# A change to a kernel

A Trainium2 kernel in raw Bass. Each change is traced through the code before it is run; then its result is given, and at the end why.

## The inputs

From the reference program:

~~~python
D_MODEL = 1024
BATCH = 1
SEQ = 1024
DEPTH = 1
GLA_HEADS = 4
GLA_DK = 64
GLA_DV = 128
GLA_RANK = 16
GLA_TAU = 16.0
GLA_CHUNK = 16
DIFF_HEADS = 4
DIFF_DH = 64
DIFF_DV = 2 * DIFF_DH
Q_BLOCK = 128
ALIBI_MAX_BIAS = 8.0
D_FF = 2816
EPS = 1e-6
N_BRANCH = 2
N_MOD = 9
GLA_KW = GLA_HEADS * GLA_DK
GLA_VW = GLA_HEADS * GLA_DV
DIFF_QW = DIFF_HEADS * 2 * DIFF_DH
DIFF_VW = DIFF_HEADS * DIFF_DV
IN_SIZES = (GLA_KW, GLA_KW, GLA_VW, GLA_VW, GLA_RANK, DIFF_QW, DIFF_QW, DIFF_VW, N_BRANCH * D_MODEL)
IN_COLS = GLA_KW * 2 + GLA_VW * 2 + GLA_RANK + DIFF_QW * 2 + DIFF_VW + N_BRANCH * D_MODEL
kernel_name = "hybrid_gla_diffattn_macaron_adaln"
_drawn_inputs = setup_inputs
def setup_inputs(seed: int = 0) -> dict:
    key = jax.random.key(seed)
    ks = jax.random.split(key, 24)
    L, D = DEPTH, D_MODEL
    nrm = jax.random.normal
    def gain(k, n):
        return 1.0 + 0.02 * nrm(k, (L, n), jnp.float32)
    return {
        "x": nrm(ks[0], (BATCH, SEQ, D), jnp.float32),
        "c": nrm(ks[1], (BATCH, D), jnp.float32),
        "w_ada": nrm(ks[2], (L, D, N_MOD * D), jnp.float32) * (0.5 * D ** -0.5),
        "b_ada": 0.02 * nrm(ks[3], (L, N_MOD * D), jnp.float32),
        "ffn1_norm": gain(ks[4], D),
        "ffn1_w_in": nrm(ks[5], (L, D, 2 * D_FF), jnp.float32) * D ** -0.5,
        "ffn1_w_out": nrm(ks[6], (L, D_FF, D), jnp.float32) * D_FF ** -0.5,
        "mix_norm": gain(ks[7], D),
        "w_in": nrm(ks[8], (L, D, IN_COLS), jnp.float32) * D ** -0.5,
        "gla_alpha_w2": nrm(ks[9], (L, GLA_RANK, GLA_KW), jnp.float32) * GLA_RANK ** -0.5,
        "gla_alpha_b": 0.1 * nrm(ks[10], (L, GLA_KW), jnp.float32),
        "gla_head_norm": gain(ks[11], GLA_DV),
        "diff_lq1": 0.1 * nrm(ks[12], (L, DIFF_DH), jnp.float32),
        "diff_lk1": 0.1 * nrm(ks[13], (L, DIFF_DH), jnp.float32),
        "diff_lq2": 0.1 * nrm(ks[14], (L, DIFF_DH), jnp.float32),
        "diff_lk2": 0.1 * nrm(ks[15], (L, DIFF_DH), jnp.float32),
        "diff_head_norm": gain(ks[16], DIFF_DV),
        "w_branch_a": nrm(ks[17], (L, GLA_VW, D), jnp.float32) * GLA_VW ** -0.5,
        "w_branch_b": nrm(ks[18], (L, DIFF_VW, D), jnp.float32) * DIFF_VW ** -0.5,
        "w_out": nrm(ks[19], (L, D, D), jnp.float32) * D ** -0.5,
        "ffn2_norm": gain(ks[20], D),
        "ffn2_w_in": nrm(ks[21], (L, D, 2 * D_FF), jnp.float32) * D ** -0.5,
        "ffn2_w_out": nrm(ks[22], (L, D_FF, D), jnp.float32) * D_FF ** -0.5,
        "final_norm": 1.0 + 0.02 * nrm(ks[23], (D,), jnp.float32),
    }
def setup_inputs(seed=0):
    import zlib
    import numpy as np
    out = dict(_drawn_inputs(seed))
    spreads = {}
    factors = {'b_ada': 2.951,
     'ffn1_norm': 8.0,
     'mix_norm': 8.0,
     'gla_alpha_b': 8.0,
     'gla_head_norm': 23.342,
     'diff_lq1': 7.387,
     'diff_lk1': 3.125,
     'diff_lq2': 64.0,
     'diff_lk2': 6.233,
     'diff_head_norm': 64.0,
     'ffn2_norm': 30.442,
     'final_norm': 8.42}
    for name, (base, spread) in spreads.items():
        noise = np.random.default_rng([zlib.crc32(name.encode()), seed]).standard_normal(out[name].shape)
        drawn = base * np.exp(spread * noise) if base else spread * noise
        out[name] = __import__('jax').numpy.asarray(drawn.astype(out[name].dtype))
    for name, factor in factors.items():
        out[name] = (out[name] * factor).astype(out[name].dtype)
    return out
~~~

## The kernel

This version passes the check below. Parts that the changes do not touch are left out, as marked.

~~~python
import numpy as np
import concourse.bass as bass
from concourse import mybir
from contextlib import ExitStack
import itertools
F32 = mybir.dt.float32
F32R = mybir.dt.float32r
I32 = mybir.dt.int32
ALU = mybir.AluOpType
ACT = mybir.ActivationFunctionType
AX = mybir.AxisListType
P = 128
D = 1024
S = 1024
KT = D // P
TT = S // P
HALF = S // 2
D_FF = 2816
FT = D_FF // P
PAIRS = FT // 2
# ... lines 21 to 27 left out
DOWN_STEPS = 7 * PAIRS
FFN_HS = 8 + TILE_HS + DOWN_STEPS
GLA_H, GLA_DK, GLA_DV, GLA_RANK, GLA_TAU = 4, 64, 128, 16, 16.0
DIFF_H, DIFF_DH, DIFF_DV, ALIBI = 4, 64, 128, 8.0
# ... lines 32 to 60 left out
READS = 4 * 7
# ... lines 62 to 68 left out
def build_program(nc, a, out):
    ctx = ExitStack()
    with ctx:
        def sb(name, shape, dt=F32):
            return ctx.enter_context(nc.sbuf_tensor(name, shape, dt))
        def sem(name):
            return ctx.enter_context(nc.semaphore(name))
        ident = sb("ident", [P, P])
        ones = sb("ones", [P, P])
# ... lines 78 to 81 left out
        gate_c = sb("gate_c", [P, 2, KT])
        dsh = sb("dsh", [P, 2, 4])
        c_act = sb("c_act", [P, KT])
        eps_c = sb("eps_c", [P, 1])
# ... lines 86 to 90 left out
        rs_col = sb("rs_col", [P, 4])
# ... lines 92 to 97 left out
        w_raw = sb("w_raw", [P, SLOTS, D])
        w_hi = sb("w_hi", [P, SLOTS, D], F32R)
        w_lo = sb("w_lo", [P, SLOTS, D], F32R)
        def stage():
            return ExitStack()
        def at(st_, name, shape, dt=F32):
            return st_.enter_context(nc.sbuf_tensor(name, shape, dt))
        FRONT = 18 * 1024
        with stage() as st_:
            at(st_, "pad_pro", [P, FRONT // 4])
            x_tile = [at(st_, f"x_tile{j}", [P, D])[:] for j in range(TT)]
            at(st_, "pad_sq", [P, 32 * 1024 // 4])
            ada_full = at(st_, "ada_full", [P, 2 * KT, D])
        with stage() as st_:
            at(st_, "pad_acc", [P, 10 * 1024 // 4])
            ada_acc01 = [at(st_, f"ada_acc{j}", [P, D])[:] for j in range(2)]
# ... lines 114 to 116 left out
        with stage() as st_:
            root_diag = at(st_, "root_diag", [P, TT, P])
            sq_out = at(st_, "sq_out", [P, D])
        with stage() as st_:
            at(st_, "pad_un", [P, (FRONT + 32 * 1024) // 4])
# ... lines 122 to 125 left out
        with stage() as st_:
# ... lines 127 to 129 left out
            ada_acc = at(st_, "ada_acc", [P, D])
# ... lines 131 to 136 left out
        with stage() as st_:
            at(st_, "pad_x", [P, 8 * 1024 // 4])
            x_op = at(st_, "x_op", [P, 3, 2, HALF], F32R)
# ... lines 140 to 144 left out
            s2_a = at(st_, "s2_a", [P, 5, HALF])
            q01 = at(st_, "q01", [P, PAIRS, HALF])
            q11 = at(st_, "q11", [P, PAIRS, HALF])
            s2_b = at(st_, "s2_b", [P, 4, HALF])
        with stage() as st_:
            at(st_, "pad_diag", [P, 64 * 1024 // 4])
            gain_diag = at(st_, "gain_diag", [P, 4, P])
        with stage() as st_:
            at(st_, "pad_out", [P, FRONT // 4])
            o_tile = [at(st_, f"o_tile{j}", [P, D])[:] for j in range(8)]
        u2_b, u3_b, g0_b, g1_b = [bufs[:, j, :] for j in range(4)]
        mixer_stage = ctx.enter_context(stage())
        def sm(name, shape, dt=F32):
            return at(mixer_stage, name, shape, dt)
        far = sm("far", [P, 9 * S])
        rar = sm("rar", [P, 8 * S], F32R)
        u_hi = sm("u_hi", [P, 2, KT, HALF], F32R)
# ... lines 162 to 167 left out
        rstd = [ffn_rstd, mix_rstd, ffn_rstd, ffn_rstd]
# ... lines 169 to 229 left out
        ps = [ctx.enter_context(nc.psum_tensor(f"ps{i}", [P, HALF], F32)) for i in range(8)]
# ... lines 231 to 234 left out
        vec_t = sem("vec_t")
        vecT_ready = sem("vecT_ready")
        c_ready = sem("c_ready")
        x_in = [sem(f"x_in{j}") for j in range(TT // 2)]
        x_t = sem("x_t")
        h_act = sem("h_act")
# ... lines 241 to 246 stand in the diff
        half_used = sem("half_used")
        dsh_ready = sem("dsh_ready")
        gate_ready = sem("gate_ready")
        hs_high = sem("hs_high")
        hs_ready = sem("hs_ready")
        hs_used = sem("hs_used")
# ... lines 253 to 272 left out
        ln_ready = sem("ln_ready")
# ... lines 274 to 285 left out
        x_ready = sem("x_ready")
        sum_pool = sem("sum_pool")
        sum_dve = sem("sum_dve")
        acc_done = sem("acc_done")
        y_ready = sem("y_ready")
# ... lines 291 to 371 left out
        y_t = sem("y_t")
        o_ready = sem("o_ready")
# ... lines 374 to 376 left out
        block = ctx.enter_context(nc.Block())
# ... lines 378 to 387 left out
        piece_at = {what: n for n, what in enumerate(pieces)}
# ... lines 389 to 399 left out
        ring_at = {what: n for n, what in enumerate(ring)}
        chunk_at = {what: n for n, what in enumerate(w for w in ring if w[0] == "T")}
        pairs = [(hd, i, cc) for hd in range(DIFF_H) for i in range(TT) for cc in range(i // 4 + 1)]
        pair_at = {what: n for n, what in enumerate(pairs)}
# ... lines 404 to 420 left out
        def first_ready(engine, n):
            if n % 2 == 0:
                engine.wait_ge(first_done, n // 2 + 1)
            else:
                engine.wait_ge(unit_done, MB + U_HEAD + n // 2 + 1)
# ... lines 426 to 431 stand in the diff
            else:
                engine.wait_ge(h_act, i // 2 + 1 if i < TT else i - 3)
        def x_group(i):
            return (i // 2, i % 2) if i < 2 * TT else (4 * (i // 8 - 2) + i % 8 // 2, i % 2)
        by_half = [(hf, k) for hf in range(2) for k in range(KT)]
        LATE = KT - SLOTS
        by_product = [(hf, 4 * kg + j) for hf, kg in ((1, 0), (0, 1), (0, 0), (1, 1)) for j in range(4)]
# ... lines 439 to 444 left out
        def added(n):
            return [x for j, x in enumerate(SQUARES[n]) if x[0] in [y[0] for y in SQUARES[n][:j]]]
# ... lines 447 to 454 left out
        def root_place(n, hf):
            return ms_bank(n, hf)[:] if n in (1, 2) else rstd[n][hf]
# ... lines 457 to 464 left out
        def half(hf):
            return slice(hf * HALF, (hf + 1) * HALF)
        def tile(t):
            return slice(t * P, (t + 1) * P)
# ... lines 469 to 475 left out
        def k_products(eng, t, c, levels):
            for l in levels:
                e = first_halves(ed[c][:, l * P:(l + 1) * P], l)
                mult = eng.tensor_tensor(e, e, first_halves(gk[c][:, tile(t)], l), ALU.mult)
            return mult
# ... lines 481 to 490 left out
        def down_hs(f, n):
            return f * FFN_HS + 8 + TILE_HS + n
# ... lines 493 to 501 left out
        def hs_place(n):
            r = ring_of(n)
            return w_hi[:, r // 2, hs_cols(r)], w_lo[:, r // 2, hs_cols(r)]
        def wa_count(n):
            return n // FFN_HS * (TILE_HS + DOWN_STEPS) + n % FFN_HS - 8 + 1
        def down_bank(p):
            return 0 if p % 2 else 4
# ... lines 509 to 527 left out
        def weight_sum(engine, f, n, odd):
# ... lines 529 to 533 left out
            if which in (Q_S3, Q_S4):
                engine.wait_ge(hs_ready, down_hs(f, k if which == Q_S3 else PAIRS + k) + 1)
# ... lines 536 to 542 left out
            elif which == Q_S1:
                engine.tensor_tensor(q2, q2, q3, ALU.add).then_inc(done, 1)
# ... lines 545 to 753 left out
        def _(pool):
# ... lines 755 to 820 left out
            def adds(n, first=0, last=2 * KT):
                for hf, k in SQUARES[n][first:last]:
                    if k == 0:
                        continue
                    pool.wait_ge(sq_ready, sq_count(n, hf, k))
                    c = add_count(n, hf, k)
                    if k >= 2:
                        pool.wait_ge(sq_used, c - 1)
                    nc.gpsimd.tensor_tensor(rstd[n][hf], rstd[n][hf], sq_b[n][c % 2], ALU.add).then_inc(sq_used, 1)
# ... lines 830 to 952 left out
        def _(act):
# ... lines 954 to 958 left out
            def squares(n, first, last):
                for hf, k in SQUARES[n][first:last]:
                    h_final(n, hf, k)
                    out_ = rstd[n][hf]
                    if (hf, k) in added(n):
                        c = add_count(n, hf, k)
                        if c > 2:
                            act.wait_ge(sq_used, c - 2)
                        out_ = sq_b[n][c % 2]
                    nc.scalar.activation(out_, h[:, k, half(hf)], ACT.Square).then_inc(sq_ready, 1)
            def root(n, hf):
                act.wait_ge(ms_done, 2 * n + hf - 1)
                nc.scalar.activation(root_place(n, hf), ms_bank(n, hf)[:], ACT.Ln, bias=eps_c[:, 0:1],
                                     scale=1.0 / D).then_inc(ln_ready, 1)
                act.wait_ge(ln_ready, 2 * n + hf + 1)
                nc.scalar.activation(root_place(n, hf), root_place(n, hf), ACT.Exp,
                                     scale=-0.5).then_inc(rstd_ready, 1)
# ... lines 976 to 1137 left out
            def mixer():
# ... lines 1139 to 1178 left out
                def gla_rms(t):
                    n = piece_at["ms", t]
                    act.wait_ge(piece_ready, n + 1)
                    nc.scalar.activation(og_rs, ps[4 + n % 2][:], ACT.Ln, bias=eps_c[:, 0:1],
                                         scale=1.0 / GLA_DV).then_inc(piece_used, 1)
# ... lines 1184 to 1243 left out
                def rms_b(hd, hf):
                    n = 2 * hd + hf
                    act.wait_ge(obsq_ready, 4 * n + 4)
                    nc.scalar.activation(ssq[:], ssq[:], ACT.Ln, bias=eps_c[:, 0:1],
                                         scale=1.0 / DIFF_DV).then_inc(bln_ready, 1)
                    act.wait_ge(bln_ready, n + 1)
                    nc.scalar.activation(ssq[:], ssq[:], ACT.Exp, scale=-0.5).then_inc(brs_ready, 1)
# ... lines 1251 to 1257 left out
                def divide(hd, i):
                    act.wait_ge(comb_ready, TT * hd + i + 1)
                    x = sc_b[i % 2][0][:, 0:(i + 1) * P]
                    nc.scalar.activation(x, x, ACT.Copy, scale=rec[:, i % 2, 0:1]).then_inc(a_ready, 1)
# ... lines 1262 to 1356 left out
            def x_copy(i):
                t, kg = x_group(i)
                tokens = slice(t % 4 * P, (t % 4 + 1) * P)
                out_ = h[:, 4 * kg:4 * kg + 4, tile(t)] if i < 2 * TT else unf[:, t // 4 + 2 * kg, :, tokens]
# ... lines 1361 to 1363 left out
            def x_root(hf):
                tokens = slice(4 * hf, 4 * hf + 4)
                act.wait_ge(sq_ready, 8 * hf + 8)
                nc.scalar.activation(x_rs[:, tokens], x_ss[:, tokens], ACT.Ln, bias=eps_c[:, 0:1],
                                     scale=1.0 / D).then_inc(ln_ready, 1)
                act.wait_ge(ln_ready, hf + 1)
                nc.scalar.activation(x_rs[:, tokens], x_rs[:, tokens], ACT.Exp, scale=-0.5).then_inc(rstd_ready, 1)
            def first_norm():
                act.wait_ge(scale_ready, 1)
                act.wait_ge(h_act, 4 * TT - 4)
                for hf, k in by_half:
                    j = piece(0, hf, k)
                    un = un_place(0, hf, k)
                    if k % 2:
                        nc.scalar.activation(un, un, ACT.Identity, bias=mod[:, k:k + 1],
                                             scale=scale_c[:, 0, k:k + 1]).then_inc(un2_ready, 1)
# ... lines 1380 to 1406 left out
            mixer()
            nc.scalar.preload_act_table_set("natural_log_exp_and_others")
            first_root(2, 0, 14)
            classic_high(1, 0)
            norm(2)
# ... lines 1412 to 1423 stand in the diff
            for j in range(4):
                act.wait_ge(y_t, 8 + j + 1)
                nc.scalar.activation(o_tile[4 + j][:, half(0)], ps[j][:], ACT.Copy,
                                     scale=rs_col[:, j:j + 1]).then_inc(o_ready, 1)
            act.wait_ge(o_ready, 12)
            act.dma_start(out[0][(TT - 1) * P:S, half(0)], o_tile[TT - 1][:, half(0)]).then_inc(o_stored, 16)
        @block.vector
        def _(dve):
            def chunk(m):
                acc = acc_of(m)
                for k in range(KT):
                    piece_ = ada_full[:, KT * m + k, :]
                    dve.wait_ge(ada_in[m * KT // 2 + k // 2], 32)
                    if k == 0:
                        nc.vector.tensor_scalar(acc, piece_, c_act[:, 0:1], None, ALU.mult).then_inc(ada_used, 1)
                    else:
                        dve.wait_ge(ada_used, KT * m + k)
                        nc.vector.scalar_tensor_tensor(acc, piece_, c_act[:, k:k + 1], acc,
                                                       ALU.mult, ALU.add).then_inc(ada_used, 1)
            def ada_piece(m, q):
# ... lines 1444 to 1447 left out
                if q < 2:
                    if not (isinstance(m, int) and m == 2):
                        dve.wait_ge(ada_sum, m)
                    nc.vector.tensor_scalar(acc, ada_half[:, c, :], c_act[:, 0:1], None,
                                            ALU.mult).then_inc(half_used, 1)
                else:
                    dve.wait_ge(half_used, i - 1)
                    nc.vector.scalar_tensor_tensor(acc, ada_half[:, c, :], c_act[:, k:k + 1],
                                                   acc, ALU.mult, ALU.add).then_inc(half_used, 1)
            def chunk_out(m):
                dve.wait_ge(ada_sum, m + 1)
                nc.vector.tensor_tensor(mod[:, bass.ds(m * KT, KT)], sum_cols(m), vecT[:, bass.ds(m * KT, KT)],
                                        ALU.add).then_inc(mod_ready, 1)
            def scale(n, g):
                m = 3 * n + 1
                dve.wait_ge(mod_ready, m + 1)
                nc.vector.scalar_tensor_tensor(scale_c[:, n, :], mod[:, m * KT:(m + 1) * KT], 1.0, fm(g),
                                               ALU.add, ALU.mult).then_inc(scale_ready, 1)
            def out_residual(m, hf):
# ... lines 1467 to 1470 left out
                nc.vector.scalar_tensor_tensor(h[:, m, half(hf)], ps[2 * ((m + 1) % 4) + hf][:],
                                               mod[:, 5 * KT + m:5 * KT + m + 1], h[:, m, half(hf)],
                                               ALU.mult, ALU.add).then_inc(res_ready, 1)
            def un_of(n, i):
# ... lines 1475 to 1480 left out
                nc.vector.scalar_tensor_tensor(un_place(n, hf, k), root_place(n, hf), scale_c[:, n, k:k + 1],
                                               h[:, k, half(hf)], ALU.mult, ALU.mult).then_inc(un_ready, 1)
            def low_of(n, i):
# ... lines 1484 to 1486 left out
                nc.vector.scalar_tensor_tensor(lo, un_place(n, hf, k), mod[:, 3 * n * KT + k:3 * n * KT + k + 1],
                                               hi.bitcast(F32), ALU.add, ALU.subtract).then_inc(ulo_dve, 1)
            def norm(n, first=0):
                dve.wait_ge(scale_ready, n + 1)
                for i in range(first, 2 * KT + 1):
# ... lines 1492 to 1499 left out
            def first_norm():
                dve.wait_ge(scale_ready, 1)
                dve.wait_ge(h_act, 20)
                for i in range(0, 2 * KT + 2, 2):
                    if i == KT:
                        dve.wait_ge(h_act, 28)
                    if i < 2 * KT:
                        hf, k = by_half[i]
                        un = un_place(0, hf, k)
                        nc.vector.tensor_scalar(un, un, scale_c[:, 0, k:k + 1], mod[:, k:k + 1], ALU.mult,
                                                ALU.add).then_inc(un_ready, 2)
# ... lines 1511 to 1529 left out
            def adds(n, first, last):
                for hf, k in added(n)[first:last]:
                    c = add_count(n, hf, k)
                    dve.wait_ge(sq_ready, sq_count(n, hf, k))
                    if c > 1:
                        dve.wait_ge(sq_used, c - 1)
                    nc.vector.tensor_tensor(rstd[n][hf], rstd[n][hf], sq_b[n][c % 2], ALU.add).then_inc(sq_used, 1)
            def final_gain(k):
                return vecT[:, ROWS["final_norm"][0] + k:ROWS["final_norm"][0] + k + 1]
            def final_y(k):
                nc.vector.scalar_tensor_tensor(h[:, k, half(0)], h[:, k, half(0)], final_gain(k), rstd[3][0],
                                               ALU.mult, ALU.mult).then_inc(y_ready, 1)
# ... lines 1542 to 1545 left out
            def token_sums(q):
# ... lines 1547 to 1551 left out
                for i in range(3):
# ... lines 1553 to 1569 left out
                    nc.vector.scalar_tensor_tensor(u11, u11, shift, u00, ALU.add, ALU.subtract).then_inc(t_dve, 1)
# ... lines 1571 to 1577 left out
            def classic_prod(f, t, hf):
# ... lines 1579 to 1581 left out
                else:
                    dve.wait_ge(hs_used, f * FFN_HS + 4 * t + 4)
                g = (g0_b, g1_b)[hf]
                nc.vector.tensor_tensor(prod_place(t, hf), g, ps[4 - 4 * t + 2 + hf][:], ALU.mult).then_inc(prod_ready, 1)
# ... lines 1586 to 1608 left out
            def x_low(f, n):
                dve.wait_ge(x_high, f * DOWN_STEPS + n + 1)
                nc.vector.tensor_tensor(x_op[:, n % 3, 1, :], x_raw[:, n % 4, :], x_op[:, n % 3, 0, :].bitcast(F32),
                                        ALU.subtract).then_inc(x_ready, 1)
            def fast_tile(f, t):
# ... lines 1614 to 1622 left out
                dve.wait_ge(hs_used, n + 2)
                nc.vector.tensor_tensor(u2_b, u2_b, ps[b + 1][:], ALU.add).then_inc(tile_step, 1)
                some_pieces(1 if i1 - i0 == 6 else 0)
                dve.wait_ge(tile_step, step(f, t, U2))
                dve.wait_ge(hs_used, n + 3)
                nc.vector.tensor_tensor(u3_b, u2_b, ps[b + 3][:], ALU.add).then_inc(tile_step, 1)
                if summed_in(f, t) is not None:
                    chunk_out(summed_in(f, t))
                if summed_in(f, t) in (2, 8):
                    m = summed_in(f, t)
                    dve.wait_ge(mod_ready, m + 1)
                    nc.vector.tensor_scalar(gate_c[:, f, :], mod[:, m * KT:(m + 1) * KT], 0.5, None,
                                            ALU.mult).then_inc(gate_ready, 1)
                some_pieces(1)
                dve.wait_ge(tile_step, step(f, t, U3))
                dve.wait_ge(hs_used, n + 4)
                nc.vector.tensor_tensor(g1_b, u3_b, ps[b + 2][:], ALU.add).then_inc(tile_step, 1)
# ... lines 1640 to 1643 left out
                dve.wait_ge(hs_used, n + 6)
                nc.vector.tensor_tensor(g0_b, u3_b, ps[b + 3][:], ALU.add).then_inc(tile_step, 1)
                some_pieces(2)
                dve.wait_ge(silu_ready, 2 * (f * FT + t) + 2)
                if t % 2 == 0:
                    dve.wait_ge(hid_out, 16 * (f * DOWN_STEPS + 7 * (t // 2)))
                nc.vector.tensor_tensor(prod_place(t, 0), g0_b, ps[b][:], ALU.mult).then_inc(tile_step, 1)
                dve.wait_ge(hs_used, n + 7)
                nc.vector.tensor_tensor(u2_b, u2_b, ps[b + 2][:], ALU.add).then_inc(tile_step, 1)
                dve.wait_ge(tile_step, step(f, t, C01))
                nc.vector.tensor_tensor(prod_place(t, 1), g1_b, u2_b, ALU.mult).then_inc(tile_step, 1)
                hidden_sums(t, tile_step, step(f, t, PROD1), f if t == LAST else None)
            def reads(f, p):
                mu, hf = ((0, 1), (0, 1), (0, 0), (1, 0), (1, 0), (0, 0), (1, 1))[p]
                dve.wait_ge(hs_used, down_hs(f, (p + 1) * PAIRS))
                dve.wait_ge(acc_done, READS * f + 4 * p)
                for j in range(4):
# ... lines 1661 to 1666 stand in the diff
                    if n > 3:
                        x_low(f, n)
                    if k == 1 and p > 0:
                        reads(f, p - 1)
                    for j, at_step in enumerate(ADD_AT):
                        if at_step == n:
                            adds(2 * f + 1, j, j + 1)
# ... lines 1674 to 1678 left out
                    if f == 1 and 44 <= n < 48:
                        dve.wait_ge(sq_ready, sq_count(3, 1, n - 44))
                        nc.vector.tensor_scalar(h[:, n - 44, half(1)], h[:, n - 44, half(1)], final_gain(n - 44), None,
                                                ALU.mult).then_inc(y_ready, 1)
                    if f == 1 and 60 <= n < 64:
                        nc.vector.tensor_scalar(gain_diag[:, n - 60, :], ident[:], final_gain(4 + n - 60), None,
                                                ALU.mult).then_inc(diag_ready, 1)
# ... lines 1686 to 1691 left out
            def ffn(f):
# ... lines 1693 to 1696 left out
                if f == 0:
                    scale(1, "mix_norm")
                    scale(2, "ffn2_norm")
# ... lines 1700 to 1704 left out
            def low_scaled(out_, x, scale, hi, done):
                nc.vector.scalar_tensor_tensor(out_, x, scale, hi.bitcast(F32), ALU.mult, ALU.subtract).then_inc(done, 1)
            def mixer():
# ... lines 1708 to 1733 left out
                def diagonal(t, c):
                    nc.vector.tensor_tensor(qk[c], gq[c][:, tile(t)], gk[c][:, tile(t)],
                                            ALU.mult).then_inc(qk_ready, 1)
                def scores(t, c):
# ... lines 1738 to 1740 left out
                    for hh in range(2):
                        s_h = st[:, tile(2 * c + hh)]
                        nc.vector.tensor_scalar(s_h, ident[:], ps[6][:, 448 + hh:449 + hh], None,
                                                ALU.mult).then_inc(chain, 1)
                    n = (2 * LEVELS + 1) * (CT * t + c)
                    for l in range(LEVELS):
                        for hh in range(2):
                            cols = slice(l * P // 2, (l + 1) * P // 2)
                            dve.wait_ge(chain, n + 2 * l + hh + 1)
                            last = nc.vector.copy_predicated(second_halves(st[:, tile(2 * c + hh)], l),
                                                             blocks(mask[:, cols], l), blocks(ps[6 + hh][:, cols], l))
                            last.then_inc(pred_ready if (l, hh) == (LEVELS - 1, 1) else chain, 1)
                def update_state(t, c):
# ... lines 1754 to 1756 left out
                    else:
                        nc.vector.scalar_tensor_tensor(state[:, c, :], state[:, c, :], dec[:, t % 2, c:c + 1],
                                                       ps[0][:, tile(c)], ALU.mult, ALU.add).then_inc(state_ready, 1)
                def norm_a(t):
                    dve.wait_ge(grs_ready, t + 1)
                    nc.vector.tensor_tensor(ya[:, :, tile(t)], og.rearrange("p (h t) -> p h t", h=GLA_H),
                                            og_rs.rearrange("p (h t) -> p h t", h=GLA_H), ALU.mult).then_inc(ya_ready, 1)
                dve.wait_ge(gqk_act, 4)
                dve.wait_ge(gqk_dve, 4)
                def products(t, c):
# ... lines 1767 to 1775 left out
                    dve.tensor_tensor(e, e, k, ALU.mult).then_inc(mult_dve, 1)
# ... lines 1777 to 1797 left out
                def maxima(hd, i):
# ... lines 1799 to 1820 left out
                    nc.vector.tensor_scalar(nmx[:, i % 2, :], mx[:, i % 2, i // 4, :], -1.0, None,
                                            ALU.mult).then_inc(nmx_ready, 1)
                def combine(hd, i):
# ... lines 1824 to 1833 left out
                    nc.vector.scalar_tensor_tensor(sc_b[i % 2][0][:, 0:w], sc_b[i % 2][1][:, 0:w],
                                                   ratio[:, i % 2:i % 2 + 1], sc_b[i % 2][0][:, 0:w],
                                                   ALU.mult, ALU.add).then_inc(comb_ready, 1)
# ... lines 1837 to 1843 left out
                def gate_r(hd, hf):
                    dve.wait_ge(r_ready, 2 * hd + hf + 1)
                    nc.vector.scalar_tensor_tensor(ya[:, hd, half(hf)], ya[:, hd, half(hf)], gains[:, 0:1], r_b,
                                                   ALU.mult, ALU.mult).then_inc(rt_ready, 1)
                def out_b(hd, i):
# ... lines 1849 to 1854 left out
                    nc.vector.tensor_tensor(og[:, tile(i % 4)], og[:, tile(i % 4)], ps[3][:, P:2 * P],
                                            ALU.add).then_inc(ob_ready, 1)
                def norm_b(hd, hf):
# ... lines 1858 to 1861 left out
                    nc.vector.tensor_tensor(on.rearrange("p (t d) -> p t d", t=4), og.rearrange("p (t d) -> p t d", t=4),
                                            ssq[:].rearrange("p (t o) -> p t o", o=1).broadcast_to([P, 4, P]),
                                            ALU.mult).then_inc(on_ready, 1)
                def keep_b(hd, hf):
                    dve.wait_ge(on_t, 2 * hd + hf + 1)
                    nc.vector.tensor_scalar(yb[:, hd, half(hf)], ps[1 + ring_at["out", hd, hf] % 2][:], gains[:, 1:2],
                                            None, ALU.mult).then_inc(yb_ready, 1)
# ... lines 1869 to 1933 left out
                for br in range(2):
# ... lines 1935 to 1937 left out
                    for m in range(KT):
# ... lines 1939 to 1944 left out
                        for hf in range(2):
# ... lines 1946 to 1948 left out
                            if br == 0:
                                sig = z[m][:, half(hf)] if m < EARLY else sig_b[hf]
                                nc.vector.tensor_tensor(z[m][:, half(hf)], sig, product,
                                                        ALU.mult).then_inc(zz_ready, 1)
                            else:
                                nc.vector.tensor_tensor(sig_b[hf], sig_b[hf], product, ALU.mult).then_inc(gz_ready, 1)
                                dve.wait_ge(gz_ready, 2 * m + hf + 1)
                                nc.vector.tensor_tensor(z[m][:, half(hf)], z[m][:, half(hf)], sig_b[hf],
                                                        ALU.add).then_inc(zz_ready, 1)
# ... lines 1958 to 1962 left out
            def x_copy(i):
                t, kg = x_group(i)
                dve.wait_ge(x_t, i + 1)
                nc.vector.tensor_copy(h[:, 4 * kg:4 * kg + 4, tile(t)],
# ... lines 1967 to 1969 left out
            dve.wait_ge(vec_t, 1)
# ... lines 1971 to 1973 left out
            nc.vector.tensor_scalar(gains[:, 1:2], fm("diff_head_norm"), 1.0 - LAM_INIT, None,
                                    ALU.mult).then_inc(gains_ready, 1)
# ... lines 1976 to 1979 left out
            for j in range(2):
                nc.vector.tensor_tensor_reduce(out=lamj[:], in0=lamv[0:1, 2 * j, :], in1=lamv[0:1, 2 * j + 1, :],
                                               scale=1.0, scalar=0.0, op0=ALU.mult, op1=ALU.add,
# ... lines 1983 to 1989 left out
            nc.vector.tensor_scalar(lams[:, 5:6], lams[:, 4:5], -LAM_INIT, None, ALU.add).then_inc(lam_ready, 1)
            chunk(1)
            chunk_out(0)
            chunk_out(1)
            scale(0, "ffn1_norm")
            first_norm()
            ffn(0)
            second_norm()
# ... lines 1998 to 2009 stand in the diff
            def three(out_, w, x, start, stop):
                for q, (i, j) in enumerate(((0, 0), (0, 1), (1, 0))):
                    mm = nc.tensor.matmul(out_, w[i], x[j], start=(start and q == 0), stop=(stop and q == 2))
                return mm
            def mean_square(n, hf):
                pe.wait_ge(sq_used, half_added(n, hf))
                nc.tensor.matmul(ms_bank(n, hf)[:], ones[:], rstd[n][hf], start=True, stop=True).then_inc(ms_done, 1)
            def first_units():
                for hf, k in by_half:
# ... lines 2019 to 2021 left out
                    for q, u in enumerate((u_hi, u_lo)):
# ... lines 2023 to 2033 left out
            def column_sums(m):
# ... lines 2035 to 2039 left out
                for j in range(KT):
                    mm = nc.tensor.matmul(sum_cols(m)[:, j:j + 1], acc[:, tile(j)], ones[:, 0:1], start=True, stop=True)
                mm.then_inc(ada_sum, 1)
            def project(n, slot, bank, first=None, made=None):
                pe.wait_ge(w_split, n + 1)
                for k in range(KT):
                    if first is not None:
                        pe.wait_ge(made, first + 2 * k + 2)
# ... lines 2048 to 2054 left out
            def classic(f, t):
                n = 2 * f
                for hf in ((0, 1), (1, 0))[t]:
# ... lines 2058 to 2060 left out
                    for k, i in order:
                        unit = 2 * t + i
                        pe.wait_ge(hs_ready, (2 if k < 4 else 4) if (f, t) == (0, 0) else f * FFN_HS + 2 * unit + 2)
# ... lines 2064 to 2070 left out
                        if k == KT - 1:
                            if hf == (1, 0)[t]:
                                mm.then_inc(hs_used, 2)
# ... lines 2074 to 2077 left out
            def product(n, block, bank, first):
                pe.wait_ge(hs_ready, n + 1)
                ring = ring_of(n)
                hi, lo = block
                for k in range(4):
                    c = slice(ring % 2 * HALF + k * P, ring % 2 * HALF + (k + 1) * P)
                    w = (w_hi[:, ring // 2, c], w_lo[:, ring // 2, c])
                    for q, (i, x) in enumerate(((0, hi), (0, lo), (1, hi))):
                        mm = nc.tensor.matmul(ps[bank][:], w[i], x[:, k, :], start=(first and k == 0 and q == 0),
                                              stop=(k == 3 and q == 2), skip_group_check=True)
                mm.then_inc(hs_used, 1)
# ... lines 2089 to 2091 left out
            def fast_tile(f, t):
# ... lines 2093 to 2112 left out
                k = f * (FT - CLASSIC) + t - CLASSIC
                pe.wait_ge(p1_kept, k + 1)
                product(n + 4, B10, b, False)
                if fresh:
                    sums_in(f, t, "T4")
                pe.wait_ge(tile_step, step(f, t, U3))
# ... lines 2119 to 2127 stand in the diff
                    elif n == PAIRS:
                        pe.wait_ge(tile_step, step(f, LAST, PROD1))
                    elif k == 0:
                        pe.wait_ge(acc_done, READS * f + 4 * (p - 1))
                    pe.wait_ge(hs_ready, down_hs(f, n) + 1)
                    pe.wait_ge(x_ready, f * DOWN_STEPS + n + 1)
                    w_h, w_l = hs_place(down_hs(f, n))
                    for m in range(4):
                        for q, (w, x) in enumerate(((w_h, 0), (w_h, 1), (w_l, 0))):
                            mm = nc.tensor.matmul(ps[down_bank(p) + m][:], w[:, tile(m)], x_op[:, n % 3, x, :],
                                                  start=(p in (0, 1, 3) and k == 0 and q == 0),
                                                  stop=(k == PAIRS - 1 and q == 2), skip_group_check=True)
                    mm.then_inc(hs_used, 1)
# ... lines 2141 to 2148 left out
            def mixer():
                first_units()
                free = [None, (low_ready, 2), (gqk_act, 2), (gqk_act, 4), (gqk_dve, 2), (gqk_dve, 4)]
                def unit(u):
                    if 2 <= u <= 6:
                        pe.wait_ge(*free[u - 1])
                    elif u > 6:
# ... lines 2156 to 2158 left out
                def turn_v(src, bank, gate):
                    for t in range(TT):
                        mm = nc.tensor.transpose(ps[bank + t // 4][:, tile(t % 4)], src[:, tile(t)], ident[:])
# ... lines 2162 to 2189 left out
                def decays(t, c):
                    for p in range(3):
# ... lines 2192 to 2194 left out
                        for q, la in enumerate((la_hi, la_lo)):
# ... lines 2196 to 2198 left out
                def scores(t, c):
# ... lines 2200 to 2220 left out
                    if t < TT - 1:
                        n = piece_at["T", t, c]
                        free_piece(n)
                        nc.tensor.transpose(ps[4 + n % 2][:, 0:P], ed[c][:, (LEVELS + 1) * P:EC],
                                            ident[:]).then_inc(piece_ready, 1)
# ... lines 2226 to 2238 left out
                def sum_squares(t):
# ... lines 2240 to 2242 left out
                    nc.tensor.matmul(ps[4 + n % 2][:], ones[:], og_sq, start=True, stop=True).then_inc(piece_ready, 1)
# ... lines 2244 to 2450 left out
            for i in range(4 * TT):
                t, kg = x_group(i)
                if i == 5:
                    pe.wait_ge(vec_in, 16 * len(ROWS))
                    nc.tensor.transpose(ps[7][:, 0:N_ROWS], vec[0:N_ROWS, :], ident[0:N_ROWS, 0:N_ROWS]).then_inc(vec_t, 1)
                if i == 2 * TT:
                    pe.wait_ge(lam_s, 2)
                    nc.tensor.matmul(ps[6][:, 0:2], ones[0:1, :], lams[0:1, 0:2], start=True, stop=True).then_inc(lam_ps, 1)
                if i < 2 * TT and kg == 0:
                    pe.wait_ge(x_in[t // 2], 32)
                if i >= 2 * TT and kg == 0:
# ... lines 2462 to 2464 left out
                for k in range(4):
                    out_, block = ps[X_BANK[i % 4]][:, tile(k)], x_tile[t][:, tile(4 * kg + k)]
                    if i < 2 * TT:
                        mm = nc.tensor.transpose(out_, block, ident[:])
                    else:
                        mm = nc.tensor.matmul(out_, block, root_diag[:, t, :], start=True, stop=True)
                mm.then_inc(x_t, 1)
                if i == 3 * TT - 1:
                    column_sums(0)
                if i == 4 * TT - 1:
                    column_sums(1)
            pe.wait_ge(h_act, 4 * TT - 4)
# ... lines 2477 to 2504 stand in the diff
         "gla_alpha_w2", "gla_alpha_b", "gla_head_norm", "diff_lq1", "diff_lk1", "diff_lq2", "diff_lk2",
         "diff_head_norm", "w_branch_a", "w_branch_b", "w_out", "ffn2_norm", "ffn2_w_in", "ffn2_w_out",
         "final_norm"]
def kernel(**inputs):
    import concourse.bacc as bacc
# ... lines 2510 to 2516 left out
    out = nc.dram_tensor("out_h", (1, S, D), F32, kind="ExternalOutput").ap()
# ... lines 2518 to 2520 left out
~~~

## The check

Each version is built for the chip and then run in the instruction-level simulator with its race detector on. The run must end, and the outputs must be finite and agree with the reference within bounds. A version can fail by a data race, a semaphore race, a deadlock, NaN or inf, wrong values, a read of memory that it has not written, or a refusal by the build. The simulator fills memory that was never written with NaN and refuses most reads of bytes that still belong to an earlier tile.

## Change 1, to the kernel above

~~~diff
--- before.py
+++ after.py
@@ -241,6 +241,7 @@
         ada_in = [sem(f"ada_in{j}") for j in range(KT)]
         ada_used = sem("ada_used")
         quarter_in, QUARTER_BASE = ada_in[:7], (32, 32, 32, 32, 32, 32, 32)
+        block_done, BLOCK_BASE = vec_t, 1
         h_dve = sem("h_dve")
         root_ready = sem("root_ready")
         half_in = [sem(f"half_in{j}") for j in range(2)]
@@ -426,6 +427,7 @@
         def q_scale(hd):
             return 4.0 ** hd
         X_BANK = (0, 1, 4, 5)
+        GAIN_BANK = (5, 6, 7, 4)
         def x_copied(engine, i):
             if i < TT and i % 2:
                 engine.wait_ge(h_dve, i // 2 + 1)
@@ -1412,12 +1414,12 @@
             ffn(1)
             for i in range(8):
                 kg, t = i // 4, i % 4
-                if i in (2, 3):
-                    squares(3, 8 + 2 * i, 10 + 2 * i)
+                if i in (2, 4):
+                    squares(3, 10 + i, 12 + i)
                 act.wait_ge(y_t, i + 1)
                 nc.scalar.activation(o_tile[t][:, half(kg)], ps[i][:], ACT.Copy).then_inc(o_ready, 1)
             act.wait_ge(ms_done, 6)
-            nc.scalar.activation(rs_col[:], ps[7][:, 0:4], ACT.Ln, bias=eps_c[:, 0:1], scale=1.0 / D).then_inc(ln_ready, 1)
+            nc.scalar.activation(rs_col[:], ps[4][:, 0:4], ACT.Ln, bias=eps_c[:, 0:1], scale=1.0 / D).then_inc(ln_ready, 1)
             act.wait_ge(ln_ready, 8)
             nc.scalar.activation(rs_col[:], rs_col[:], ACT.Exp, scale=-0.5).then_inc(rstd_ready, 1)
             act.wait_ge(rstd_ready, 8)
@@ -1661,6 +1663,14 @@
                     m = 4 * mu + j
                     nc.vector.scalar_tensor_tensor(h[:, m, half(hf)], ps[down_bank(p) + j][:], gate_c[:, f, m:m + 1],
                                                    h[:, m, half(hf)], ALU.mult, ALU.add).then_inc(acc_done, 1)
+            def last_read(j):
+                if j < 3:
+                    dve.wait_ge(block_done, BLOCK_BASE + j + 1)
+                else:
+                    dve.wait_ge(hs_used, down_hs(1, DOWN_STEPS))
+                dve.wait_ge(acc_done, 2 * READS - 4)
+                nc.vector.scalar_tensor_tensor(h[:, 4 + j, half(1)], ps[down_bank(6) + j][:], gate_c[:, 1, 4 + j:5 + j],
+                                               h[:, 4 + j, half(1)], ALU.mult, ALU.add).then_inc(acc_done, 1)
             def down(f):
                 for n in range(DOWN_STEPS):
                     p, k = divmod(n, PAIRS)
@@ -1998,12 +2008,15 @@
             mixer()
             norm(2)
             ffn(1)
-            reads(1, 6)
-            adds(3, 10, 14)
+            for j in range(4):
+                last_read(j)
+                if j > 0:
+                    adds(3, 9 + j, 10 + j)
+            adds(3, 13, 14)
             dve.wait_ge(rstd_ready, 8)
             for j in range(4):
                 dve.wait_ge(y_t, 12 + j + 1)
-                nc.vector.tensor_scalar(o_tile[4 + j][:, half(1)], ps[4 + j][:], rs_col[:, j:j + 1], None,
+                nc.vector.tensor_scalar(o_tile[4 + j][:, half(1)], ps[GAIN_BANK[j]][:], rs_col[:, j:j + 1], None,
                                         ALU.mult).then_inc(o_dve, 1)
         @block.tensor
         def _(pe):
@@ -2119,9 +2132,53 @@
                 product(n + 5, T4, b + 3, True)
                 pe.wait_ge(tile_step, step(f, t, C11))
                 product(n + 6, B11, b + 2, False)
+            def last_steps():
+                def block(m, steps):
+                    for n in steps:
+                        if m == 0:
+                            pe.wait_ge(hs_ready, down_hs(1, n) + 1)
+                            pe.wait_ge(x_ready, DOWN_STEPS + n + 1)
+                        w_h, w_l = hs_place(down_hs(1, n))
+                        for q, (w, x) in enumerate(((w_h, 0), (w_h, 1), (w_l, 0))):
+                            mm = nc.tensor.matmul(ps[down_bank(6) + m][:], w[:, tile(m)], x_op[:, n % 3, x, :],
+                                                  start=False, stop=(n == DOWN_STEPS - 1 and q == 2),
+                                                  skip_group_check=True)
+                        if m == 3:
+                            mm.then_inc(hs_used, 1)
+                        elif n == DOWN_STEPS - 1:
+                            mm.then_inc(block_done, 1)
+                first, last = (DOWN_STEPS - 3, DOWN_STEPS - 2), (DOWN_STEPS - 1,)
+                block(0, first)
+                block(1, first)
+                turn_y(0)
+                turn_y(1)
+                block(0, last)
+                block(2, first)
+                block(1, last)
+                turn_y(2)
+                turn_y(3)
+                block(3, first)
+                block(2, last)
+                block(3, last)
+            def turn_y(i):
+                kg, t = i // 4 % 2, 4 * (i // 8) + i % 4
+                if i % 4 == 0:
+                    pe.wait_ge(y_ready, (8, 12, 4)[i // 4])
+                if i // 4 == 0:
+                    pe.wait_ge(acc_done, 2 * READS - 4)
+                if i // 4 == 1:
+                    pe.wait_ge(acc_done, 2 * READS - 4 + i - 3)
+                if i >= 8:
+                    pe.wait_ge(o_ready, i - 7)
+                for k in range(4 * kg, 4 * kg + 4):
+                    mm = nc.tensor.transpose(ps[i % 8][:, tile(k - 4 * kg)], h[:, k, tile(t)], ident[:])
+                mm.then_inc(y_t, 1)
             def down(f):
                 for n in range(DOWN_STEPS):
                     p, k = divmod(n, PAIRS)
+                    if f == 1 and n == DOWN_STEPS - 3:
+                        last_steps()
+                        break
                     if n == 0:
                         pe.wait_ge(tile_step, step(f, LAST - 1, PROD1))
                         pe.wait_ge(mod_ready, 8 + f)
@@ -2477,28 +2534,23 @@
             ffn(0)
             mixer()
             ffn(1)
-            for i in range(12):
-                kg, t = i // 4 % 2, 4 * (i // 8) + i % 4
-                if i % 4 == 0:
-                    pe.wait_ge(y_ready, (8, 12, 4)[i // 4])
-                if i == 4:
-                    pe.wait_ge(acc_done, 2 * READS)
-                if i >= 8:
-                    pe.wait_ge(o_ready, i - 7)
-                for k in range(4 * kg, 4 * kg + 4):
-                    mm = nc.tensor.transpose(ps[i % 8][:, tile(k - 4 * kg)], h[:, k, tile(t)], ident[:])
-                mm.then_inc(y_t, 1)
-            pe.wait_ge(o_ready, 8)
+            for i in range(4, 10):
+                turn_y(i)
+            pe.wait_ge(o_ready, 5)
             pe.wait_ge(sq_used, half_added(3, 1))
             for j in range(4):
-                mm = nc.tensor.matmul(ps[7][:, j:j + 1], rstd[3][1][:, tile(j)], ones[:, 0:1], start=True, stop=True)
+                mm = nc.tensor.matmul(ps[4][:, j:j + 1], rstd[3][1][:, tile(j)], ones[:, 0:1], start=True, stop=True)
             mm.then_inc(ms_done, 1)
+            turn_y(10)
+            turn_y(11)
             pe.wait_ge(diag_ready, 4)
             for j in range(4):
                 if j == 3:
                     pe.wait_ge(ln_ready, 8)
+                else:
+                    pe.wait_ge(o_ready, 6 + j)
                 for k in range(4):
-                    mm = nc.tensor.matmul(ps[4 + j][:, tile(k)], h[:, 4 + k, tile(4 + j)], gain_diag[:, k, :], start=True,
+                    mm = nc.tensor.matmul(ps[GAIN_BANK[j]][:, tile(k)], h[:, 4 + k, tile(4 + j)], gain_diag[:, k, :], start=True,
                                           stop=True)
                 mm.then_inc(y_t, 1)
 NAMES = ["x", "c", "w_ada", "b_ada", "ffn1_norm", "ffn1_w_in", "ffn1_w_out", "mix_norm", "w_in",
~~~

### Trace

1. The diff in order.
   - Semaphores: `block_done` aliases `vec_t`, with `BLOCK_BASE = 1`.
   - `GAIN_BANK = (5, 6, 7, 4)` is added.
   - ScalarE: the last squares of norm 3 move from trips i = 2, 3 to i = 2, 4 (indices 12–13 and 14–15), and `rs_col` is made from `ps[4]` instead of `ps[7]`.
   - VectorE: `last_read(j)` replaces `reads(1, 6)`, with `adds` interleaved. The gain evacuation uses `GAIN_BANK`.
   - TensorE: `last_steps` runs steps 74, 75, 76 of the second FFN block by block over banks 4–7, with `turn_y(0..3)` into banks 0–3 in between. `down` breaks at n = 74.
   - TensorE tail: turns 4–9, the mean square into `ps[4]`, turns 10 and 11, then the gain products.

2. Constants. `PAIRS` = 11, `DOWN_STEPS` = 77 and `READS` = 28, so `2 * READS - 4` = 52. Step 74 gives p, k = 6, 8, and step 76 gives 6, 10. `down_bank(6)` = 4, so blocks 0–3 are banks 4–7. `start=False` agrees with the old `p in (0, 1, 3) and k == 0`. Each block keeps the order 74, 75, 76, so every accumulation is unchanged.

3. `block_done`. The printed increment of `vec_t` is the single one after the early transpose of `vec`, bringing it to 1. The new increments come from block(0,last), block(1,last) and block(2,last), giving 2, 3, 4. `last_read(j)` waits for j + 2, that is 2, 3, 4. The Trainium skill's TensorE page says MATMULs complete in program order, so each value has one meaning. Closed on the printed lines.

4. `hs_used`. Block 3 increments once for each of steps 74, 75 and 76, in that order, and is the last block of each step, so 77 still means step 76 is wholly done. Could VectorE or the weight loads need step 74 released before step 76 is ready? `x_op` has three slots, `n % 3`: 74 in slot 2, 75 in slot 0, 76 in slot 1. Slot 1 was last used by 73, which completed in the ordinary loop. The weight ring's waits are left out, so its depth is not settled here.

5. Does PE stop for ever at `turn_y(0)`? It waits `y_ready` ≥ 8 and `acc_done` ≥ 52. `reads(1, 5)` runs on VectorE at n = 67 (k = 1, p = 6), so 52 does not depend on steps 74–76. The eight `y_ready` counts need `final_y(0..3)`, which must lie within VectorE's `ffn(1)`, ahead of `last_read(0)`. The place of PE's `mean_square(3, 0)` is left out. If it lay at n ≥ 74 it would be cut off by the `break`; no printed line shows that.

6. ScalarE against VectorE at the end. ScalarE copies i = 0, 1, then squares 12, 13, which need `acc_done` 53, 54. These come from `last_read(0)` and `last_read(1)` after block(0,last) and block(1,last). VectorE's `adds` 10 follows `last_read(1)`, 11 follows `last_read(2)`, and 12 and 13 follow `last_read(3)`. The squares behind `adds` 10 and 11 are those two. Square 14's reuse of its `sq_b` slot needs add 10, already issued by then. No cycle appears.

7. PSUM banks in the tail.
   - `turn_y(4..7)` waits `acc_done` 53, 54, 55, 56, so `last_read(j)` has read bank 4 + j.
   - The sums into `ps[4]` wait `o_ready` 5, which is ScalarE's copy out of `ps[4]`.
   - The gain products go to banks 5, 6, 7 after `o_ready` 6, 7, 8, and to bank 4 after `ln_ready` 8, once Ln has read it.
   - Turns 8–11 wait `o_ready` 1–4 for banks 0–3.
   
   `y_t` counts 1–10, then 11 and 12, then 13–16, matching both readers. These close.

8. SBUF of the early copies. `turn_y(0)` now raises `y_t` to 1 before steps 74–76 are over. ScalarE then runs, for i = 0, `act.wait_ge(y_t, i + 1)` and writes `o_tile[t][:, half(kg)]`, i.e. `o_tile[0][:, half(0)]`. Does that memory hold anything PE still reads? Each `with stage()` closes before the next opens, so the stages start at one common base.
   - `o_tile` follows `pad_out` of `FRONT` = 18432 bytes, so `o_tile[0]` is bytes 18432–22528 and its half 0 is 18432–20480.
   - `x_op` follows `pad_x` of 8192 bytes. Its shape is 3 × 2 × 512 fp32 = 12288 bytes, so it occupies 8192–20480.
   - Each slot is 4096 bytes. Slot 2 starts at 16384, and its second part `x_op[:, 2, 1, :]` is 18432–20480.
   
   The two ranges are the same 2048 bytes on all partitions.

9. Who reads those bytes late? 74 % 3 = 2, so slot 2 holds step 74's operand, and `(w_h, 1)` reads its low part. PE's order is block(0,first), block(1,first), `turn_y(0)`, `turn_y(1)`, block(0,last), block(2,first), block(1,last), `turn_y(2)`, `turn_y(3)`, block(3,first). So block(2,first) and block(3,first), both containing n = 74, read `x_op[:, 2, 1, :]` after the increment that releases ScalarE.

10. Does some other wait hold ScalarE's copy back? For i = 0 the printed wait is `y_t` ≥ 1 alone; the squares with their `acc_done` waits start only at i = 2. A hidden wait inside ScalarE's `ffn(1)` for step 74's release is conceivable, but its printed duties there do not call for one. PE waits for no `o_ready` before block(2,first) or block(3,first). Formerly the first turn stood after all 77 steps on PE's in-order queue, so `y_t` ≥ 1 covered every read of `x_op`. That ordering has been removed, and nothing printed replaces it.

11. Other copies. `o_tile[1]` to `o_tile[3]` begin at 22528, past `x_op`. What lies there is left out, so only `o_tile[0]` is certain from the printed sizes. The lost values would also be wrong: output rows would stand in for the low part of step 74 in blocks 2 and 3.

12. Weighing. The semaphore counts and PSUM hand-overs close. The possible deadlock depends on unseen lines. The first fault met is ScalarE's write of `o_tile[0][:, half(0)]` against PE's later reads of `x_op[:, 2, 1, :]`: the same bytes, with no wait between them. The race detector should report this ahead of any comparison of values. The forecast is a data race.

Verdict before the run: it fails with a data race (chance of passing: 6 in 100).

### Result

The version failed with a data race.

~~~text
RaceCondition: Single-core race (core 0)
WRITE(o_tile0) without proper synchronization with prior op READ(x_op) which is PE instruction #9778, but this WRITE is only synchronized with PE instructions through #9769.
Prior Instruction I-22239 :  PE Matmult out=[dt.float32@ps6_set:[[512, 128], [1, 512]]] in=[dt.float32r@x_op_set+2560:[[3072, 128], [1, 512]], dt.float32r@w_hi_set+1792:[[3072, 128], [1, 128]]] start_tensor_calc=False stop_tensor_calc=False tile_size=(128, 128) tile_position=(0, 0) 
Current Instruction I-6719 : ACT Activation wait:S[y_t]>=1 out=[dt.float32@o_tile0_set:[[1024, 128], [1, 512]]] in=[dt.float32@ps0_set:[[512, 128], [1, 512]], 0, 1, 0] func=ActivationFunctionType.Copy  update:S[o_ready]++1
~~~

## Trying a fix

Steps 8 to 10 found it: `x_op+2560` is slot 2's low part, read for step 74 by block 2 (`ps6`, PE #9778); `y_t>=1` covers PE only through #9769. ScalarE must also wait for block 3's step-74 increment of `hs_used`, leaving PE's interleaving intact.

~~~diff
--- before.py
+++ after.py
@@ -1413,4 +1413,5 @@
             norm(2)
             ffn(1)
+            act.wait_ge(hs_used, down_hs(1, DOWN_STEPS - 2))
             for i in range(8):
                 kg, t = i // 4, i % 4
~~~

The count is reached when block 3 finishes step 74, the last read of slot 2; slots 0 and 1 end at byte 16384, below `o_tile[0]`. PE reaches that point without any `o_ready` or `sq_ready` from the tail, so no wait cycle is added. It also follows `block(0, last)`, hence `x_ready` and `hs_ready` for step 76. Left-out store waits or `SQUARES` order could still hide a second fault, but a pass is likely. Chance of passing: 83 in 100.

The patched version passed the check.

The pass confirms that the added wait cures the race: ScalarE's copy now follows block 3's step 74, the last read of that slot. It was not run on a chip. The change keeps its order on TensorE and gives up ScalarE's tail work before block 3 has finished step 74; copies 1 to 3 and the squares of trip i = 2 are held too, though no printed line shows that they need it. That the wait closes no cycle rested partly on left-out lines; the run bears it out.

## Why change 1 failed

The rule is from the Trainium skill's overview: engines run independently, and unsynchronised concurrent access to the same memory is a real hazard. In the starting kernel every turn stood after all 77 steps on the in-order TensorE stream, so ScalarE's wait on `y_t` also covered every read of `x_op`.

A chip would be exposed: TensorE could read output rows as an operand. Not run there.

The trace in hindsight. The forecast of a data race was right. Steps 8 to 10 decided it, and they hold.

The message settles step 10's doubt: no hidden wait covers the read. The patched version's pass shows, in the simulator, that neither step 4's ring depth nor step 5's place of `mean_square(3, 0)`, both on left-out lines, stops the run. Step 6's `acc_done` 53 and 54 for the squares also rested on the left-out `h_final`; the run finds no fault there. The possible deadlock that step 12 left open does not occur in the patched version, nor does step 11's doubt about the other copies show as a fault in it; since that version holds copies 1 to 3 as well, its pass does not tell whether they needed the wait.

To carry over. When a change moves a semaphore increment earlier on an engine's stream, take each consumer that it releases and work out the bytes that consumer reads or writes, overlaid stages included. Then check whether any instruction now issued after the increment still writes those bytes, or reads those that the consumer writes, with no other wait to order the two.
